# A change to a kernel

A Trainium2 kernel in raw Bass. Each change is traced through the code before it is run; then its result is given, and at the end why.

## The inputs

From the reference program:

~~~python
D_MODEL = 1024
BATCH = 1
SEQ = 512
DEPTH = 1
DEC_BATCH = 8
DEC_SEQ = 1
PAST_LEN = 2048
PAGE_SIZE = 128
N_HEADS = 16
HEAD_DIM = 64
N_KV_HEADS = 4
GROUP = N_HEADS // N_KV_HEADS
WINDOW = 128
BLOCK = 128
ROPE_THETA = 500000.0
ROPE_DIM = HEAD_DIM // 4
Q_WIDTH = N_HEADS * HEAD_DIM
KV_WIDTH = N_KV_HEADS * HEAD_DIM
POOL_WINDOWS = (2, 4, 8, 16)
POOL_GROUPS = 4
POOL_WIDTH = D_MODEL // 2
POOL_GROUP_DIM = POOL_WIDTH // POOL_GROUPS
POOL_STATE = max(POOL_WINDOWS) - 1
N_MEM = 256
MEM_HEADS = 4
MEM_HEAD_DIM = 64
MEM_WIDTH = MEM_HEADS * MEM_HEAD_DIM
N_BRANCHES = 3
IN_SIZES = (Q_WIDTH, KV_WIDTH, KV_WIDTH, POOL_WIDTH, MEM_WIDTH, N_BRANCHES * D_MODEL)
IN_WIDTH = sum(IN_SIZES)
N_EXPERT_GROUPS = 4
EXPERTS_PER_GROUP = 4
N_EXPERTS = N_EXPERT_GROUPS * EXPERTS_PER_GROUP
TOP_K_INNER = 2
D_EXPERT = 512
ALPHA = (2.0 * DEPTH) ** 0.25
BETA = (8.0 * DEPTH) ** -0.25
LN_EPS = 1e-5
kernel_name = 'hybrid_swa_pool_memxattn_hmoe_step'
~~~

The reference program's inputs, by name, type and shape:

~~~text
x_prompt: float32 [1, 512, 1024]
x_sample: float32 [8, 1, 1024]
cache_win_k: float32 [1, 8, 128, 4, 64]
cache_win_v: float32 [1, 8, 128, 4, 64]
state_pool: float32 [1, 8, 15, 512]
cache_mem_k: float32 [1, 8, 256, 4, 64]
cache_mem_v: float32 [1, 8, 256, 4, 64]
mem_prompt: float32 [1, 256, 1024]
w_in: float32 [1, 1024, 5376]
sinks: float32 [1, 16]
w_pool_mix: float32 [1, 4, 128, 128]
pool_scale: float32 [1, 512]
w_mem_k: float32 [1, 1024, 256]
w_mem_v: float32 [1, 1024, 256]
w_branch_a: float32 [1, 1024, 1024]
w_branch_b: float32 [1, 512, 1024]
w_branch_c: float32 [1, 256, 1024]
w_out: float32 [1, 1024, 1024]
ln1_g: float32 [1, 1024]
ln1_b: float32 [1, 1024]
w_group: float32 [1, 1024, 4]
b_group: float32 [1, 4]
w_router: float32 [1, 1024, 4, 4]
b_router: float32 [1, 4, 4]
w_gate: float32 [1, 16, 1024, 512]
w_up: float32 [1, 16, 1024, 512]
w_down: float32 [1, 16, 512, 1024]
ln2_g: float32 [1, 1024]
ln2_b: float32 [1, 1024]
~~~

## The kernel

This version passes the check below. Parts that the changes do not touch are left out, as marked.

~~~python
from contextlib import ExitStack
import concourse.bass as bass
from concourse import mybir
F32 = mybir.dt.float32
F32R = mybir.dt.float32r
I32 = mybir.dt.int32
ALU = mybir.AluOpType
ACT = mybir.ActivationFunctionType
AX = mybir.AxisListType
P = 128
D = 1024
KD = D // P
SEQ, NS = 512, 8
T = SEQ + NS
TH = T // 2
TT = 5
TR = T // TT
NB = SEQ // P
HD, NH, NKV, GRP = 64, 16, 4, 4
# ... lines 20 to 22 left out
PST = 15
NG, EG = 4, 4
NE = NG * EG
DE = 512
CAP = P
NOVER = 8
ALPHA = 2.0 ** 0.25
EPS = 1e-5
# ... lines 31 to 36 left out
MPW = MT // 2 * P
PW = 2048
C_ID, C_ROT, C_COS, C_SIN, C_MASK = 0, 128, 256, 776, 1296
C_POOL, C_UP, C_ONE, C_I4, C_I16, C_B1, C_TOK, C_BM, C_I8, C_END = (
    1552, 1616, 1720, 1848, 1852, 1868, 1884, 1889, 1897, 1905)
NCH = NE + NOVER
G_LT, G_BK, G_CH, G_ROW, G_END = 0, 256, 272, 272 + NCH + 1, 272 + NCH + 1 + CAP
Q_SINK, Q_SINKR, Q_PSC, Q_BIAS, Q_END = 0, 16, 17, 21, 41
def decoder_step(nc, a, o):
    ctx = ExitStack()
    with ctx:
        def sem(name):
            return ctx.enter_context(nc.semaphore(name))
        def at(name, offset, shape, dt=F32):
            return nc.alloc_sbuf_tensor_at(name, shape, dt, offset=offset)
        RING, X, Z, OAL = 16512, 74880, 109120, 142400
        OB, OC, ML, CON, PRM, VV, TAIL = 159040, 175680, 184000, 200640, 208320, 211200, 222464
        SL = MPW * 4
# ... lines 55 to 62 left out
        mhi = at("mhi", Z, [P, 8, T], F32R)
# ... lines 64 to 68 left out
        mlo = at("mlo", ML, [P, 8, T], F32R)
        con = at("con", CON, [P, C_END])
        prm = at("prm", PRM, [P, Q_END])
        wmix = at("wmix", PRM + 192, [P, 4, P])
        wrt = at("wrt", PRM + 192 + 2048, [P, KD, 20])
# ... lines 74 to 110 left out
        wohi = at("wohi", X, [P, KD, D], F32R)
        wolo = at("wolo", OAL, [P, KD, D], F32R)
        hall = at("hall", RING + 2 * SL, [TR, TT, D])
        xrow = [at(f"xrow{s}", RING + 2 * SL + 20480 + s * 4096, [TR, D]) for s in range(2)]
        ht = at("ht", RING + 2 * SL + 28672, [P, KD, TR])
        lng = at("lng", VV, [P, D])
        lnb = at("lnb", VV + 4096, [P, D])
# ... lines 118 to 146 stand in the diff
        dest = at("dest", K0 + 288, [P, NCH], I32)
        wslot = at("wslot", K0 + 384, [P, NCH])
        spare = at("spare", K0 + 480, [P, NCH])
        prow = at("prow", K0 + 576, [P, 1])
# ... lines 151 to 156 stand in the diff
            [RING + SL, RING, HALL + 20480, VV, HALL, HALL + MR] + [X + s * MR for s in range(6)])]
        assert (ZP + 3 + 2 * KD) % 2 == 1
        ehi = [at(f"ehi{s}", X + (6 + s) * MR, [P, PW], F32R) for s in range(3)]
# ... lines 160 to 173 left out
        ps = ctx.enter_context(nc.psum_tensor("ps", [P, 8, 512], F32))
        h_dram = nc.dram_tensor("h_dram", (T, D), F32, kind="Internal").ap()
        f_dram = nc.dram_tensor("f_dram", (T + P, D), F32, kind="Internal").ap()
        ident = con[:, C_ID:C_ID + P]
        upper = con[0:TR, C_UP:C_UP + TR]
        ones = con[0:TR, C_ONE:C_ONE + P]
        id_in, con_in, x_in, m_in = sem("id_in"), sem("con_in"), sem("x_in"), sem("m_in")
# ... lines 181 to 198 left out
        qs_ok, kt_ps, kt_ok, ks_ps = sem("qs_ok"), sem("kt_ps"), sem("kt_ok"), sem("ks_ps")
        sw_ps, sw_act, sw_dve = sem("sw_ps"), sem("sw_act"), sem("sw_dve")
# ... lines 201 to 206 stand in the diff
        ht_ps, ht_out, lg_ps, lg_out = sem("ht_ps"), sem("ht_out"), sem("lg_ps"), sem("lg_out")
        rc_in, rd, gd_ok, dist_ok, r_exp, both_ok, rank_ps, list_ok, over_ok = (sem(n) for n in (
            "rc_in", "rd", "gd_ok", "dist_ok", "r_exp", "both_ok", "rank_ps", "list_ok", "over_ok"))
        slot_ps, slot_ok, wslot_ok = sem("slot_ps"), sem("slot_ok"), sem("wslot_ok")
        eraw_in = [sem(f"eraw_in{s}") for s in range(ER)]
        ehi_ok, elo_ok, e_used = sem("ehi_ok"), sem("elo_ok"), sem("e_used")
        slc_seen = sem("slc_seen")
        slc_ok, xet_ps, xet_hi, xet_lo = (sem(n) for n in ("slc_ok", "xet_ps", "xet_hi", "xet_lo"))
        xe_in, y_sent = [sem(f"xe_in{q}") for q in range(2)], sem("y_sent")
# ... lines 216 to 240 left out
        def both_dims(src, n):
            return src.rearrange("p (a n) -> p a n", a=1).broadcast_to([TR, TT, n])
# ... lines 243 to 246 left out
        block = ctx.enter_context(nc.Block())
        @block.sync
        def _(sp):
# ... lines 250 to 262 left out
            sp.dma_start(con[:, P:C_END], a["consts"][:, P:C_END]).then_inc(con_in, 16)
# ... lines 264 to 269 stand in the diff
            with sp.Fori(1, ZP // 2) as i:
# ... lines 271 to 330 left out
            def expert_piece(n, s, src, first=False):
                if not first:
                    sp.wait_ge(ehi_ok, n + 1 - ER)
                    sp.wait_ge(elo_ok, n + 1 - ER)
                sp.dma_start(eraw[s][:, :], src).then_inc(eraw_in[s], 16)
            wg = a["w_gate"].rearrange("e (p h k) n -> e h p (k n)", h=2, k=4)
            wu = a["w_up"].rearrange("e (p h k) n -> e h p (k n)", h=2, k=4)
            wd = a["w_down"].rearrange("e (p h k) n -> e h p (k n)", h=2, k=2)
            def of(w, e, h):
                return w[bass.ds(e, 1), h].rearrange("a p n -> (a p) n")
            for n in range(2):
# ... lines 342 to 365 stand in the diff
                expert_piece(14 + n, 2 + n, wd[1, n])
# ... lines 367 to 406 left out
        def _(ac):
# ... lines 408 to 447 left out
            def mixed(g):
                ac.wait_ge(mix_ps, g + 1)
                ac.activation(halves(obhi[:, g, :]), pair(g % 2), ACT.Identity,
                              scale=prm[:, Q_PSC + g:Q_PSC + g + 1]).then_inc(mix_hi, 1)
            def memt(k):
# ... lines 453 to 459 stand in the diff
                for k in range(2):
# ... lines 461 to 573 left out
            def wo_split(j):
                n = N_O + j
                split(n, n % 2, PW, 16 * (n // 2 + 1), True,
                      out=wohi[:, 2 * j:2 * j + 2, :].rearrange("p k n -> p (k n)"))
# ... lines 578 to 593 left out
            merge(KD - 1, False)
# ... lines 595 to 616 stand in the diff
                    ac.wait_ge(e_used, n - 2)
                ac.activation(ehi[s % 3][:, :], eraw[s][:, :], ACT.Copy).then_inc(ehi_ok, 1)
# ... lines 619 to 634 left out
            def expert(i, odd, y=True, more=True):
# ... lines 636 to 646 left out
                if more:
# ... lines 648 to 660 stand in the diff
            esplit(4, 4, 16)
            esplit(5, 5, 16)
# ... lines 663 to 674 left out
                y_copy(NE - 2 + q, q, 6 * NE - 2 + 2 * q, 16 * (NE - 3 + q))
# ... lines 676 to 681 stand in the diff
                        xet(c)
# ... lines 683 to 701 left out
        def _(pe):
# ... lines 703 to 752 left out
            for g in range(4):
                for u in range(4):
# ... lines 755 to 761 stand in the diff
# ... lines 762 to 987 left out
            for g, (kind, b, h) in enumerate(groups):
# ... lines 989 to 1022 left out
# ... lines 1023 to 1068 stand in the diff
            for u in range(TT):
                last = pe.matmul(ps[0:TR, 7, (u + 1) * NE:(TT + 1) * NE].rearrange("p (t n) -> p t n", n=NE),
# ... lines 1071 to 1084 stand in the diff
                pe.wait_ge(xe_in[q], arrived)
# ... lines 1086 to 1148 left out
            expert(NE // 2 - 1, 1, more=False)
            hidt(NE - 1)
            down(NE - 1, 6 * NE - 2, (1, 2))
# ... lines 1152 to 1157 stand in the diff
# ... lines 1158 to 1165 left out
        def _(ve):
# ... lines 1167 to 1178 left out
            for k in range(KD):
# ... lines 1180 to 1182 left out
                ve.tensor_tensor(xlo[:, k * T:k * T + SEQ], ps[:, 4 + k % 4, :], xhi[:, k * T:k * T + SEQ].bitcast(F32),
                                 ALU.subtract).then_inc(xt_lo, 1)
            split(1, 1, PW, True)
            with ve.Fori(0, ZP // 2 - 1) as i:
# ... lines 1187 to 1193 stand in the diff
                ve.scalar_tensor_tensor(halves(oblo[:, k, :]), pair(k % 2), prm[:, Q_PSC + k:Q_PSC + k + 1],
                                        halves(obhi[:, k, :].bitcast(F32)), ALU.mult, ALU.subtract).then_inc(mix_lo, 1)
# ... lines 1196 to 1369 left out
            def wo_split(j):
                n = N_O + j
                split(n, n % 2, PW, True, out=wolo[:, 2 * j:2 * j + 2, :].rearrange("p k n -> p (k n)"),
                      hi=wohi[:, 2 * j:2 * j + 2, :].rearrange("p k n -> p (k n)"))
            def merge(i, more, first=False):
# ... lines 1375 to 1379 left out
                ve.tensor_tensor(halves(mval[:, :]), pair(0), halves(gate[0][:, :]), ALU.mult).then_inc(m_step, 1)
                if not more:
# ... lines 1382 to 1387 stand in the diff
                ve.wait_ge(gate_out, 3 * i + 3)
                ve.tensor_tensor(halves(gate[2][:, :]), pair(2), halves(gate[2][:, :]), ALU.mult).then_inc(m_step, 1)
                ve.wait_ge(m_step, 4 * i + 4)
# ... lines 1391 to 1393 left out
                ve.wait_ge(m_hi, i + 1)
                ve.tensor_tensor(mlo[:, bass.ds(i, 1), :].rearrange("p a c -> p (a c)"), mval[:, :],
# ... lines 1396 to 1406 stand in the diff
                ve.wait_ge(step, k + 2)
                ve.bn_aggr(ls[:, 12:14], ls[:, 0:12]).then_inc(step, 1)
                ve.wait_ge(step, k + 3)
                ve.tensor_scalar(ls[:, 14:15], ls[:, 13:14], EPS, None, ALU.add).then_inc(step, 1)
            def factor(n, ls, step, k):
                if n:
                    ve.wait_ge(step, k + n)
                if n == 0:
                    ve.reciprocal(ls[:, 16:17], ls[:, 15:16]).then_inc(step, 1)
                elif n == 1:
                    ve.tensor_scalar(ls[:, 17:18], ls[:, 16:17], ls[:, 16:17], ls[:, 14:15], ALU.mult, ALU.mult)\
                      .then_inc(step, 1)
                elif n == 2:
                    ve.tensor_scalar(ls[:, 19:20], ls[:, 17:18], -0.5, 1.5, ALU.mult, ALU.add).then_inc(step, 1)
                elif n == 3:
                    ve.tensor_scalar(ls[:, 18:19], ls[:, 19:20], ls[:, 16:17], None, ALU.mult).then_inc(step, 1)
# ... lines 1423 to 1464 stand in the diff
            link(ve.scalar_tensor_tensor(gk[:, :, :], gk[:, :, :], 100.0, i4, ALU.mult, ALU.add))
            link(ve.tensor_reduce(gi[:, :], gk[:, :, :], AX.X, ALU.min))
# ... lines 1467 to 1470 left out
            def best(value, index, onehot):
# ... lines 1472 to 1474 left out
                link(ve.tensor_reduce(index[:, :], cd[:, :, :], AX.X, ALU.min))
                link(ve.tensor_tensor(onehot, i16, over(index, NE), ALU.is_equal))
            best(m1, i1, picks[:, 0])
# ... lines 1478 to 1543 stand in the diff
                                 xethi[:, :, :].rearrange("p (a k) c -> p a (k c)", a=2).bitcast(F32), ALU.subtract)\
# ... lines 1545 to 1578 left out
            esplit(4, 4)
            esplit(5, 5)
# ... lines 1581 to 1586 stand in the diff
            expert(NE // 2 - 1, 0)
            expert(NE // 2 - 1, 1, False)
            hidt(NE - 1)
# ... lines 1590 to 1595 stand in the diff
                        xet(c)
# ... lines 1597 to 1641 left out
        def _(gp):
            gp.memset(xhi[:, KD * T:XPAD].bitcast(F32), 0.0).then_inc(pad_zero, 1)
            gp.memset(xlo[:, KD * T:XPAD].bitcast(F32), 0.0).then_inc(pad_zero, 1)
            gp.memset(kodd[:, :, :], 0.0).then_inc(pads, 1)
# ... lines 1646 to 1652 stand in the diff
            gp.wait_ge(st_out, 1)
            count = [0]
            def link(ins):
                count[0] += 1
                ins.then_inc(pool_step, 1)
                gp.wait_ge(pool_step, count[0])
# ... lines 1659 to 1710 left out
            def gather(c):
                q = c % 2
# ... lines 1713 to 1718 stand in the diff
                gp.sem_inc(slc_seen, 1)
# ... lines 1720 to 1736 left out
# ... lines 1737 to 1742 stand in the diff
                        gp.wait_ge(xe_in[0], 16 * j + 16 * (NE // 2))
# ... lines 1744 to 1766 left out
    half = HD // 8
# ... lines 1768 to 1859 left out
    for name, shape in outs.items():
# ... lines 1861 to 1864 left out
~~~

## The check

Each version is built for the chip and then run in the instruction-level simulator with its race detector on. The run must end, and the outputs must be finite and agree with the reference within bounds. A version can fail by a data race, a semaphore race, a deadlock, NaN or inf, wrong values, a read of memory that it has not written, or a refusal by the build. The simulator fills memory that was never written with NaN and refuses most reads of bytes that still belong to an earlier tile. The race detector takes semaphore waits and drains, with what follows from them, as order. Queue order serves between TensorE's matmuls and transposes, except in the row-tile case below; on another engine it does not order a compute instruction's write after an earlier compute instruction's read, whatever the distance. It also counts as data races, when nothing orders them, two engines on one PSUM bank and 32-partition quadrant, reads included; two matmuls from different row tiles of one tiling mode into one bank and quadrant; and two Pool instructions in which different Q7 cores both read or both write the same 16 partitions, the cores being counted from each operand's start partition. A wait on an engine's compute instruction covers its earlier compute instructions. Most reads of SBUF or PSUM bytes last written under another tensor's name are refused, padding included.

## Change 1, to the kernel above

~~~diff
--- before.py
+++ after.py
@@ -118,29 +118,33 @@
         lstat = [at(f"lstat{s}", VV + 8192 + s * 128, [P, 32]) for s in range(2)]
         R0 = ML
         K0 = VV + 8448
+        K1 = TAIL + 5120
+        gb16 = at("gb16", TAIL, [2 * KD, P])
+        wgb = at("wgb", K1, [P, 2, KD, 20])
+        brow = at("brow", K1 + 1280, [P, 20])
+        l1stat = [at(f"l1stat{t}", TAIL + t * 96, [P, 24]) for t in range(TT)]
         def rt(name, k, shape, dt=F32):
             return at(name, R0 + k * 320, shape, dt)
-        lg = at("lg", R0, [TR, TT, 20])
+        lg = at("lg", TAIL + 512, [TR, TT, 20])
         gm, gd, gs = rt("gm", 2, [TR, TT]), rt("gd", 3, [TR, TT, 4]), rt("gs", 4, [TR, TT])
         gi, gk = rt("gi", 5, [TR, TT]), rt("gk", 6, [TR, TT, 4])
         em, cd = rt("em", 7, [TR, TT, NE]), rt("cd", 8, [TR, TT, NE])
-        picks = at("picks", R0 + 9 * 320, [TR, 2, TT, NE])
+        picks = at("picks", K1, [TR, 2, TT, NE])
+        rankc = at("rankc", K1 + 640, [TR, TT, NE])
+        tokm = at("tokm", K1 + 1152, [TR, 2, TT])
         both = rt("both", 11, [TR, TT, NE])
         m1, m2, i1, i2 = (rt(n, 12 + k, [TR, TT]) for k, n in enumerate(("m1", "m2", "i1", "i2")))
         w12 = at("w12", K0, [TR, 2, TT])
-        rankb, past = rt("rankb", 16, [TR, TT, NE]), rt("past", 17, [TR, TT, NE])
         picked = at("picked", R0 + 18 * 320, [TR, 2, TT, NE])
         slotf = rt("slotf", 20, [TR, 2, TT])
-        nfull, place = rt("nfull", 21, [TR, 2, TT]), rt("place", 22, [TR, 2, TT])
-        oc, excl, base2, incl = (rt(n, 23 + k, [TR, NE]) for k, n in enumerate(("oc", "excl", "base2", "incl")))
-        ocl = at("ocl", R0 + 27 * 320, [TR, NE, NE])
-        ovf, ovi = rt("ovf", 31, [TR, 8, NE]), at("ovi", R0 + 33 * 320, [TR, 8])
+        oc, excl, incl = (at(n, K1 + 960 + 64 * i, [TR, NE]) for i, n in enumerate(("oc", "excl", "incl")))
+        tots = at("tots", K1 + 1200, [TR, NE])
+        ltri = at("ltri", TAIL + 4096, [TR, NE, NE])
+        ocl = at("ocl", K0 + 1216, [TR, NE, NE])
+        ovf, ovi = at("ovf", K0 + 1216, [TR, 8, NE]), at("ovi", K1 + 1264, [TR, 8])
         rcon = at("rcon", R0 + 34 * 320, [P, G_END])
-        atleast = at("atleast", R0 + 40 * 320, [TR, 2, TT, NCH + 1])
-        chunk = at("chunk", R0 + 44 * 320, [TR, 2, TT, NCH])
-        chunkr = at("chunkr", R0 + 47 * 320, [TR, 2, TT, NCH], F32R)
-        chunkw = at("chunkw", R0 + 40 * 320, [TR, 2, TT, NCH])
-        tokm = at("tokm", R0 + 50 * 320, [TR, 2, TT])
+        chunkr = at("chunkr", R0 + 47 * 320, [TR, 2, TT, NE], F32R)
+        chunkw = at("chunkw", R0 + 40 * 320, [TR, 2, TT, NE])
         rowhot = at("rowhot", TAIL, [TR, 2, TT, CAP], F32R)
         ove = at("ove", K0 + 128, [P, 16], I32)
         slots = at("slots", K0 + 192, [P, NCH], I32)
@@ -151,6 +155,13 @@
         pdiag = at("pdiag", K0 + 640, [P, P])
         eone = at("eone", K0 + 1152, [P, 1])
         MR = 8192
+        B0 = RING + 2 * SL
+        brank, bchunk, bpick = (at(n, B0 + 5120 + 320 * i, [TR, TT, NE]) for i, n in enumerate(("brank", "bchunk", "bpick")))
+        bpicked = at("bpicked", B0 + 6400, [TR, 2, TT, NE])
+        bplace, bidx = (at(n, B0 + 7040 + 64 * i, [TR, 2, TT]) for i, n in enumerate(("bplace", "bidx")))
+        bhot = at("bhot", B0, [TR, 2, TT, CAP], F32R)
+        bon, bonw = (at(n, B0 + 7168 + 320 * i, [TR, 2, TT, NOVER]) for i, n in enumerate(("bon", "bonw")))
+        bonr = at("bonr", B0 + 7808, [TR, 2, TT, NOVER], F32R)
         HALL = RING + 2 * SL
         ER = 12
         eraw = [at(f"eraw{s}", offset, [P, PW]) for s, offset in enumerate(
@@ -201,6 +212,7 @@
         sm_ps, sm_act, sm_dve = sem("sm_ps"), sem("sm_act"), sem("sm_dve")
         prod_ps, gate_out, m_step, m_val, m_hi, m_lo = (sem(n) for n in (
             "prod_ps", "gate_out", "m_step", "m_val", "m_hi", "m_lo"))
+        fold_ps, fold_ok = sem("fold_ps"), sem("fold_ok")
         ln_in, xrow_in = sem("ln_in"), [sem(f"xrow_in{s}") for s in range(2)]
         h_ps, h_sum, h_stat, h_root, h_fac, h_nrm, h_gain, h_done, h_last, h_sent = (sem(n) for n in (
             "h_ps", "h_sum", "h_stat", "h_root", "h_fac", "h_nrm", "h_gain", "h_done", "h_last", "h_sent"))
@@ -264,6 +276,8 @@
             sp.dma_start(prm[:, :], a["params"]).then_inc(con_in, 16)
             sp.dma_start(wmix[:, :, :], a["w_pool_mix"].rearrange("g c d -> c g d")).then_inc(con_in, 16)
             sp.dma_start(wrt[:, :, :], a["w_route"]).then_inc(con_in, 16)
+            for n, w in enumerate(("ln1_g", "ln1_b")):
+                sp.dma_start(gb16[KD * n:KD * n + KD, :], a[w].rearrange("a (k p) -> (a k) p", p=P)).then_inc(con_in, 16)
             sp.wait_ge(xt_lo, KD + 1)
             sp.wait_ge(xt_hi, KD + 1)
             sp.dma_start(pstate[:, :], a["state_pool"].rearrange("b r c -> (b r) c")).then_inc(st_in, 16)
@@ -342,24 +356,23 @@
                 sp.wait_ge(hi_split, N_O + 3 + n)
                 sp.wait_ge(lo_split, N_O + 3 + n)
                 expert_piece(n, n, wg[0, n], True)
-            sp.wait_ge(h_sum, TT)
+            sp.wait_ge(h_sum, TT + 1)
+            sp.dma_start(rcon[:, :], a["route_consts"]).then_inc(rc_in, 16)
             expert_piece(2, 2, wu[0, 0], True)
-            sp.dma_start(rcon[:, :], a["route_consts"]).then_inc(rc_in, 16)
             for n in range(2):
                 expert_piece(6 + n, 6 + n, wu[1, n], True)
+            expert_piece(8, 8, wd[0, 0], True)
             sp.wait_ge(h_done, TT - 1)
             sp.wait_ge(h_last, 2)
+            sp.wait_ge(h_sent, 16 * TT)
             expert_piece(3, 3, wu[0, 1], True)
-            sp.wait_ge(lg_ps, TT)
-            sp.wait_ge(h_sent, 16 * TT)
+            sp.wait_ge(xe_in[0], 16)
             for n in range(2):
                 expert_piece(4 + n, 4 + n, wg[1, n], True)
-            for n in range(2):
-                expert_piece(8 + n, 8 + n, wd[0, n], True)
+            expert_piece(9, 9, wd[0, 1], True)
             expert_piece(10, 10, wg[2, 0], True)
-            sp.wait_ge(slc_seen, 2)
+            expert_piece(11, 11, wg[2, 1], True)
             sp.dma_start(f_dram[0:T, :], h_dram).then_inc(f_init, 16)
-            expert_piece(11, 11, wg[2, 1], True)
             for n in range(2):
                 expert_piece(12 + n, n, wu[2, n])
             for n in range(2):
@@ -453,7 +466,7 @@
                 ac.wait_ge(xt_ps, KD + 2 + k)
                 ac.activation(mthi[:, 2 * k:2 * k + 2, :], ps[:, 4 + k, :].rearrange("p (k m) -> p k m", k=2),
                               ACT.Copy).then_inc(xt_hi, 1)
-            ac.wait_ge(con_in, 64)
+            ac.wait_ge(con_in, 96)
             for n in range(2):
                 for k in range(2):
                     mixed(2 * n + k)
@@ -595,22 +608,31 @@
             wo_split(2)
             wo_split(3)
             def turned(t):
-                ac.wait_ge(ht_ps, t + 1)
-                if t:
+                if t < TT - 1:
+                    ac.wait_ge(ht_ps, t + 1)
+                    if t:
+                        ac.wait_ge(lg_ps, t)
+                    ac.activation(ht[:, :, :].rearrange("p (a k) c -> p a (k c)", a=2), ps[:, 4:6, 0:4 * TR], ACT.Copy)\
+                      .then_inc(ht_out, 1)
+                else:
                     ac.wait_ge(lg_ps, t)
-                ac.activation(ht[:, :, :].rearrange("p (a k) c -> p a (k c)", a=2), ps[:, 4:6, 0:4 * TR], ACT.Copy)\
-                  .then_inc(ht_out, 1)
+                    for q in range(2):
+                        ac.wait_ge(ht_ps, t + q + 1)
+                        ac.activation(ht[:, 4 * q:4 * q + 4, :].rearrange("p k c -> p (k c)"), ps[:, 4 + q, 0:4 * TR],
+                                      ACT.Copy).then_inc(ht_out, 1)
+            def rooted(t):
+                ac.wait_ge(h_stat, 4 * t + 4)
+                ac.activation(l1stat[t][0:TR, 15:16], l1stat[t][0:TR, 14:15], ACT.Sqrt).then_inc(h_root, 1)
             for t in range(TT):
-                ls = lstat[t % 2][0:TR]
-                ac.wait_ge(h_stat, 4 * t + 4)
-                ac.activation(ls[:, 15:16], ls[:, 14:15], ACT.Sqrt).then_inc(h_root, 1)
+                ls = l1stat[t][0:TR]
+                if t < TT - 1:
+                    rooted(t)
+                turned(t)
+                if t == TT - 1:
+                    rooted(t)
                 ac.wait_ge(h_fac, 5 * t + 5)
                 ac.activation(hall[:, t, :], hall[:, t, :], ACT.Identity, bias=ls[:, 20:21], scale=ls[:, 18:19])\
                   .then_inc(h_nrm, 1)
-                if t == 0:
-                    continue
-                turned(t - 1)
-            turned(TT - 1)
             def esplit(n, s, arrived, first=False):
                 ac.wait_ge(eraw_in[s], arrived)
                 if not first:
@@ -648,13 +670,15 @@
                     xet(e + 1)
                 piece(e, 4)
                 piece(e, 5)
-            ac.wait_ge(h_ps, TT)
-            for n in range(3):
-                esplit(n, n, 16, True)
+            ac.wait_ge(h_ps, TT + 1)
+            esplit(0, 0, 16, True)
+            esplit(1, 1, 16, True)
             ac.wait_ge(gd_ok, 1)
             ac.activation(gd[:, :, :], gd[:, :, :], ACT.Exp).then_inc(r_exp, 1)
             ac.wait_ge(dist_ok, 1)
             ac.activation(m2[:, :], m2[:, :], ACT.Exp).then_inc(r_exp, 1)
+            ac.activation(eone[:, :], con[:, C_ONE:C_ONE + 1], ACT.Sigmoid)
+            esplit(2, 2, 16, True)
             xet(0)
             esplit(3, 3, 16)
             gated(0, 2)
@@ -676,6 +700,7 @@
             ac.wait_ge(over_ok, 1)
             n_over = ac.value_load(ove[0:1, 8:9], min_val=0, max_val=NOVER)
             with ac.If(n_over > 0):
+                ac.wait_ge(wslot_ok, 2)
                 with ac.Fori(0, NOVER) as j:
                     with ac.If(j < n_over):
                         n, c = 6 * j + 6 * NE, j + NE
@@ -755,7 +780,7 @@
                     last = pe.transpose(ps[:, 4 + g, u * P:u * P + P],
                                         mtok[:, u % 2, (2 * g + u // 2) * P:(2 * g + u // 2) * P + P], ident)
                 last.then_inc(xt_ps, 1)
-            pe.wait_ge(con_in, 64)
+            pe.wait_ge(con_in, 96)
             for g in range(4):
                 pe.wait_ge(pooled_in, g + 1)
                 if g < 2:
@@ -1023,46 +1048,94 @@
                 last.then_inc(o_ps, 1)
                 sample(g)
             merge(0, range(2, 6), True)
+            pe.wait_ge(con_in, 96)
+            pe.wait_ge(sw_act, 4)
+            pe.wait_ge(sw_dve, 12)
+            pe.transpose(ps[:, 7, 0:2 * KD], gb16[:, :], ident[0:2 * KD, 0:2 * KD]).then_inc(fold_ps, 1)
             with pe.Fori(1, KD) as i:
                 merge(i)
+            pe.wait_ge(fold_ok, 2)
+            for k in range(KD):
+                last = pe.matmul(ps[:, 7, 64:104].rearrange("p (u n) -> p u n", u=2), con[:, C_ONE:C_ONE + P],
+                                 wgb[:, :, k, :], start=k == 0, stop=k == KD - 1)
+            last.then_inc(fold_ps, 1)
+            def block(t, k):
+                for h in range(2):
+                    out = ps[0:TR, 2 * (t % 2) + h, :]
+                    mt = slice(t * TR, t * TR + TR)
+                    pe.matmul(out, mhi[:, k, mt], wohi[:, k, h * 512:h * 512 + 512], start=k == 0, stop=False)
+                    pe.matmul(out, mlo[:, k, mt], wohi[:, k, h * 512:h * 512 + 512], start=False, stop=False)
+                    last = pe.matmul(out, mhi[:, k, mt], wolo[:, k, h * 512:h * 512 + 512], start=False,
+                                     stop=k == KD - 1)
+                if k == KD - 1:
+                    last.then_inc(h_ps, 1)
             def project(t):
-                if t >= 2:
-                    pe.wait_ge(h_sum, t - 1)
+                pe.wait_ge(h_sum, t - 1)
                 for k in range(KD):
-                    if t == 0:
+                    block(t, k)
+            def first_two():
+                pe.wait_ge(m_hi, KD - 1)
+                pe.wait_ge(m_lo, KD - 1)
+                for k in range(KD):
+                    if k % 2 == 0:
                         pe.wait_ge(lo_split, N_O + k // 2 + 1)
-                    for h in range(2):
-                        out = ps[0:TR, 2 * (t % 2) + h, :]
-                        mt = slice(t * TR, t * TR + TR)
+                    if k == KD - 1:
+                        pe.wait_ge(m_hi, KD)
+                        pe.wait_ge(m_lo, KD)
+                    for t in range(2):
+                        if k == 0:
+                            pe.wait_ge(m_step, 4 * (KD - 1) + 1 + t)
+                        block(t, k)
+            def halves_of_last():
+                t = TT - 1
+                mt = slice(t * TR, t * TR + TR)
+                pe.wait_ge(h_sum, t - 1)
+                for h in range(2):
+                    out = ps[0:TR, 2 * (t % 2) + h, :]
+                    for k in range(KD):
+                        if h == 1 and k == KD - 3:
+                            logits(t - 1)
+                            turn(t, 0)
                         pe.matmul(out, mhi[:, k, mt], wohi[:, k, h * 512:h * 512 + 512], start=k == 0, stop=False)
                         pe.matmul(out, mlo[:, k, mt], wohi[:, k, h * 512:h * 512 + 512], start=False, stop=False)
                         last = pe.matmul(out, mhi[:, k, mt], wolo[:, k, h * 512:h * 512 + 512], start=False,
                                          stop=k == KD - 1)
-                last.then_inc(h_ps, 1)
-            def route(t):
-                if t < TT - 1:
-                    pe.wait_ge(h_done, t + 1)
+                    last.then_inc(h_ps, 1)
+                    if h == 0:
+                        logits(t - 2)
+                        turn(t - 1)
+            def turn(t, half=None):
+                if half is None:
+                    pe.wait_ge(h_sum, t + 1)
                 else:
-                    pe.wait_ge(h_last, 2)
+                    pe.wait_ge(h_sum, t + half + 1)
                 if t:
                     pe.wait_ge(ht_out, t)
-                for k in range(KD):
+                for k in range(KD) if half is None else range(4 * half, 4 * half + 4):
                     last = pe.transpose(ps[:, 4 + k // 4, (k % 4) * TR:(k % 4) * TR + TR],
                                         hall[:, t, k * P:k * P + P], ident[0:TR, 0:TR])
                 last.then_inc(ht_ps, 1)
+            def logits(t):
+                if t == 0:
+                    pe.wait_ge(fold_ok, 4)
                 pe.wait_ge(ht_out, t + 1)
                 for k in range(KD):
+                    if t == TT - 1 and k == 4:
+                        pe.wait_ge(ht_out, TT + 1)
                     last = pe.matmul(ps[0:TR, 6, t * 20:t * 20 + 20], ht[:, k, :], wrt[:, k, :],
                                      start=k == 0, stop=k == KD - 1)
                 last.then_inc(lg_ps, 1)
-            pe.wait_ge(m_hi, KD)
-            pe.wait_ge(m_lo, KD)
-            project(0)
-            project(1)
-            for t in range(TT):
-                if t + 2 < TT:
-                    project(t + 2)
-                route(t)
+            first_two()
+            turn(0)
+            project(2)
+            logits(0)
+            turn(1)
+            project(3)
+            logits(1)
+            turn(2)
+            halves_of_last()
+            turn(TT - 1, 1)
+            logits(TT - 1)
             pe.wait_ge(both_ok, 1)
             flat = both[:, :, :].rearrange("p t n -> p (t n)")
             pe.matmul(ps[0:TR, 7, 0:TT * NE], upper, flat, start=True, stop=False, skip_group_check=True)
@@ -1071,14 +1144,15 @@
                                  ones[:, 0:TR], both[:, u:u + 1, :].broadcast_to([TR, TT - u, NE]),
                                  start=False, stop=u == TT - 1, skip_group_check=True)
             last.then_inc(rank_ps, 1)
-            pe.wait_ge(list_ok, 2)
             for n in range(2 * TT):
-                last = pe.matmul(ps[:, 6, P:P + NCH], rowhot[:, n // TT, n % TT, :], chunkr[:, n // TT, n % TT, :],
+                if n % TT == 0:
+                    pe.wait_ge(list_ok, n // TT + 1)
+                last = pe.matmul(ps[:, 6, P:P + NE], rowhot[:, n // TT, n % TT, :], chunkr[:, n // TT, n % TT, :],
                                  start=n == 0, stop=n == 2 * TT - 1)
             last.then_inc(slot_ps, 1)
             pe.wait_ge(list_ok, 3)
             for n in range(2 * TT):
-                last = pe.matmul(ps[:, 7, P:P + NCH], rowhot[:, n // TT, n % TT, :].bitcast(F32),
+                last = pe.matmul(ps[:, 7, P:P + NE], rowhot[:, n // TT, n % TT, :].bitcast(F32),
                                  chunkw[:, n // TT, n % TT, :], start=n == 0, stop=n == 2 * TT - 1)
             last.then_inc(slot_ps, 1)
             def xet(c, q, arrived, first=False):
@@ -1152,6 +1226,16 @@
             pe.wait_ge(over_ok, 1)
             n_over = pe.value_load(ove[0:1, 8:9], min_val=0, max_val=NOVER)
             with pe.If(n_over > 0):
+                pe.matmul(ps[:, 7, 3 * P:4 * P], con[:, C_ONE:C_ONE + P], pdiag[:, :], start=True, stop=True)\
+                  .then_inc(slot_ps, 1)
+                pe.wait_ge(list_ok, 4)
+                for n in range(2 * TT):
+                    pe.matmul(ps[:, 7, P:P + NOVER], bhot[:, n // TT, n % TT, :], bonr[:, n // TT, n % TT, :],
+                              start=n == 0, stop=n == 2 * TT - 1)
+                for n in range(2 * TT):
+                    last = pe.matmul(ps[:, 7, 2 * P:2 * P + NOVER], bhot[:, n // TT, n % TT, :].bitcast(F32),
+                                     bonw[:, n // TT, n % TT, :], start=n == 0, stop=n == 2 * TT - 1)
+                last.then_inc(slot_ps, 1)
                 with pe.Fori(0, NOVER) as j:
                     with pe.If(j < n_over):
                         n, c = 6 * j + 6 * NE, j + NE
@@ -1187,7 +1271,7 @@
                 for j in range(2):
                     split(2 * i + j + 2, j, PW)
             split(N_V, 0, PW)
-            ve.wait_ge(con_in, 64)
+            ve.wait_ge(con_in, 96)
             ve.tensor_scalar(nsink[:, :], prm[:, 0:17], -1.0, None, ALU.mult).then_inc(prep, 1)
             for k in range(4):
                 ve.wait_ge(mix_hi, k + 1)
@@ -1382,6 +1466,8 @@
                     wo_split(0)
                 ve.wait_ge(prod_ps, 5 * i + 5)
                 ve.tensor_tensor(halves(gate[1][:, :]), pair(1), halves(gate[1][:, :]), ALU.mult).then_inc(m_step, 1)
+                if not more:
+                    wo_split(1)
                 ve.wait_ge(m_step, 4 * i + 2)
                 ve.tensor_tensor(mval[:, :], mval[:, :], gate[1][:, :], ALU.add).then_inc(m_step, 1)
                 ve.wait_ge(piece_used, 2 * i + N_G + 2)
@@ -1396,11 +1482,20 @@
                                  mhi[:, bass.ds(i, 1), :].rearrange("p a c -> p (a c)").bitcast(F32),
                                  ALU.subtract).then_inc(m_lo, 1)
             merge(0, True, True)
+            ve.wait_ge(fold_ps, 1)
+            for n in range(2):
+                ve.tensor_tensor(wgb[:, n, :, :], wrt[:, :, :],
+                                 ps[:, 7, KD * n:KD * n + KD].rearrange("p (k a) -> p k a", a=1).broadcast_to([P, KD, 20]),
+                                 ALU.mult).then_inc(fold_ok, 1)
             with ve.Fori(1, KD - 1) as i:
                 merge(i, True)
             merge(KD - 1, False)
-            for j in range(1, 4):
+            for j in range(2, 4):
                 wo_split(j)
+            ve.wait_ge(fold_ps, 2)
+            ve.scalar_tensor_tensor(wrt[:, :, :], ps[:, 7, 64:84].rearrange("p (a n) -> p a n", a=1).broadcast_to([P, KD, 20]),
+                                    -1.0 / D, wgb[:, 0, :, :], ALU.mult, ALU.add).then_inc(fold_ok, 1)
+            ve.tensor_tensor(brow[:, :], ps[:, 7, 84:104], prm[:, Q_BIAS:Q_BIAS + 20], ALU.add).then_inc(fold_ok, 1)
             def spread(x, ls, step, k):
                 for h in range(2):
                     ve.bn_stats(ls[:, 6 * h:6 * h + 6], x[:, 512 * h:512 * h + 512]).then_inc(step, 1)
@@ -1423,42 +1518,67 @@
                 else:
                     ve.tensor_scalar(ls[:, 20:21], ls[:, 12:13], ls[:, 18:19], -1.0, ALU.mult, ALU.mult)\
                       .then_inc(step, 1)
-            for t in range(TT):
-                ve.wait_ge(xrow_in[t % 2], 16 * (t // 2 + 1) + 16 * (t == TT - 1))
+            count = [0]
+            def link(ins):
+                count[0] += 1
+                ins.then_inc(rd, 1)
+                ve.wait_ge(rd, count[0])
+            def logit(t):
+                ve.wait_ge(lg_ps, t + 1)
+                if t == TT - 1:
+                    ve.wait_ge(h_fac, 5 * t + 4)
+                count[0] += 1
+                ve.scalar_tensor_tensor(lg[:, t, :], ps[0:TR, 6, 20 * t:20 * t + 20], l1stat[t][0:TR, 18:19], brow[0:TR, :],
+                                        ALU.mult, ALU.add).then_inc(rd, 1)
+            def summed(t, cols):
+                ve.scalar_tensor_tensor(hall[:, t, cols], xrow[t % 2][:, cols], ALPHA,
+                                        ps[0:TR, 2 * (t % 2):2 * (t % 2) + 2, :].rearrange("p a n -> p (a n)")[:, cols],
+                                        ALU.mult, ALU.add).then_inc(h_sum, 1)
+            def stats(x, ls, h):
+                ve.bn_stats(ls[:, 6 * h:6 * h + 6], x[:, 512 * h:512 * h + 512]).then_inc(h_stat, 1)
+            for t in range(TT - 1):
+                ve.wait_ge(xrow_in[t % 2], 16 * (t // 2 + 1))
                 ve.wait_ge(h_ps, t + 1)
-                ve.scalar_tensor_tensor(hall[:, t, :], xrow[t % 2][:, :], ALPHA,
-                                        ps[0:TR, 2 * (t % 2):2 * (t % 2) + 2, :].rearrange("p a n -> p (a n)"),
-                                        ALU.mult, ALU.add).then_inc(h_sum, 1)
+                summed(t, slice(0, D))
+                if t == 0:
+                    for c in range(2):
+                        ve.tensor_scalar(tokm[:, c, :], con[0:TR, C_TOK:C_TOK + TT], float(-T), None, ALU.add)
                 ve.wait_ge(h_sum, t + 1)
-                if t >= 2:
-                    ve.wait_ge(h_nrm, t - 1)
-                spread(hall[:, t, :], lstat[t % 2][0:TR], h_stat, 4 * t)
+                spread(hall[:, t, :], l1stat[t][0:TR], h_stat, 4 * t)
                 ve.wait_ge(h_root, t + 1)
                 for n in range(5):
-                    factor(n, lstat[t % 2][0:TR], h_fac, 5 * t)
-            x = hall[:, TT - 1, :]
-            ve.wait_ge(ln_in, 32)
-            ve.wait_ge(h_nrm, TT)
-            ve.tensor_tensor(x, x, lng[0:TR, :], ALU.mult).then_inc(h_last, 1)
-            ve.wait_ge(h_last, 1)
-            ve.tensor_tensor(x, x, lnb[0:TR, :], ALU.add).then_inc(h_last, 1)
+                    factor(n, l1stat[t][0:TR], h_fac, 5 * t)
+            t = TT - 1
+            x, ls = hall[:, t, :], l1stat[t][0:TR]
+            ve.wait_ge(xrow_in[t % 2], 16 * (t // 2 + 1) + 16)
+            for h in range(2):
+                ve.wait_ge(h_ps, t + h + 1)
+                summed(t, slice(512 * h, 512 * h + 512))
+                ve.wait_ge(h_sum, t + h + 1)
+                stats(x, ls, h)
+                if h == 0:
+                    for n in range(TT - 2):
+                        logit(n)
+            ve.wait_ge(h_stat, 4 * t + 2)
+            ve.bn_aggr(ls[:, 12:14], ls[:, 0:12]).then_inc(h_stat, 1)
+            ve.wait_ge(h_stat, 4 * t + 3)
+            ve.tensor_scalar(ls[:, 14:15], ls[:, 13:14], EPS, None, ALU.add).then_inc(h_stat, 1)
+            logit(TT - 2)
+            ve.wait_ge(h_root, t + 1)
+            for n in range(4):
+                factor(n, ls, h_fac, 5 * t)
+            factor(4, ls, h_fac, 5 * t)
+            logit(TT - 1)
+            ve.wait_ge(rd, count[0])
             def esplit(n, s, first=False):
                 ve.wait_ge(ehi_ok, n + 1)
                 if not first:
                     ve.wait_ge(e_used, n - 2)
                 ve.tensor_tensor(elo[s % 3][:, :], eraw[s][:, :], ehi[s % 3][:, :].bitcast(F32), ALU.subtract)\
                   .then_inc(elo_ok, 1)
-            count = [0]
-            def link(ins):
-                count[0] += 1
-                ins.then_inc(rd, 1)
-                ve.wait_ge(rd, count[0])
             def over(x, n):
                 return x[:, :].rearrange("p (t a) -> p t a", a=1).broadcast_to([TR, TT, n])
             i4, i16 = both_dims(con[0:TR, C_I4:C_I4 + 4], 4), both_dims(con[0:TR, C_I16:C_I16 + 16], 16)
-            ve.wait_ge(lg_ps, TT)
-            link(ve.tensor_tensor(lg[:, :, :], ps[0:TR, 6, 0:20 * TT].rearrange("p (t n) -> p t n", t=TT),
-                                  both_dims(prm[0:TR, Q_BIAS:Q_BIAS + 20], 20), ALU.add))
             link(ve.tensor_reduce(gm[:, :], lg[:, :, 0:4], AX.X, ALU.max))
             ve.tensor_tensor(gd[:, :, :], lg[:, :, 0:4], over(gm, 4), ALU.subtract).then_inc(gd_ok, 1)
             link(ve.tensor_tensor(gk[:, :, :], lg[:, :, 0:4], over(gm, 4), ALU.is_lt))
@@ -1478,66 +1598,93 @@
             link(ve.scalar_tensor_tensor(em[:, :, :], picks[:, 0], NEG, em[:, :, :], ALU.mult, ALU.add))
             best(m2, i2, picks[:, 1])
             ve.tensor_tensor(both[:, :, :], picks[:, 0], picks[:, 1], ALU.add).then_inc(both_ok, 1)
+            ve.wait_ge(ln_in, 32)
+            ve.wait_ge(h_nrm, TT)
+            ve.tensor_tensor(x, x, lng[0:TR, :], ALU.mult).then_inc(h_last, 1)
+            ve.wait_ge(h_last, 1)
+            ve.tensor_tensor(x, x, lnb[0:TR, :], ALU.add).then_inc(h_last, 1)
+            def wider(x, n):
+                return x.rearrange("p c (t a) -> p c t a", a=1).broadcast_to([TR, x.shape[1], TT, n])
+            def along(x, n, c=2):
+                return x.rearrange("p (c t n) -> p c t n", c=1, t=1).broadcast_to([TR, c, TT, n])
+            def twice(x):
+                return x[:, :, :].rearrange("p (a t) n -> p a t n", a=1).broadcast_to([TR, 2, TT, NE])
+            ve.wait_ge(rank_ps, 1)
+            rank = ps[0:TR, 7, 0:TT * NE].rearrange("p (t n) -> p t n", t=TT)
+            total = ps[0:TR, 7, TT * NE:TT * NE + NE]
+            link(ve.tensor_tensor(picked[:, :, :, :], picks[:, :, :, :],
+                                  rank.rearrange("p (a t) n -> p a t n", a=1).broadcast_to([TR, 2, TT, NE]), ALU.mult))
+            link(ve.tensor_reduce(slotf[:, :, :], picked[:, :, :, :], AX.X, ALU.add))
+            ve.tensor_tensor(chunkr[:, :, :, :], picks[:, :, :, :], wider(tokm[:, :, :], NE), ALU.mult)
+            ve.wait_ge(rc_in, 16)
+            row = rcon[0:TR, G_ROW:G_ROW + CAP]
+            for c in range(2):
+                ve.tensor_tensor(rowhot[:, c:c + 1, :, :], along(row, CAP, 1), wider(slotf[:, c:c + 1, :], CAP),
+                                 ALU.is_equal).then_inc(list_ok, 1)
             ve.tensor_tensor(m2[:, :], m2[:, :], m1[:, :], ALU.subtract).then_inc(dist_ok, 1)
-            esplit(0, 0, True)
-            ve.wait_ge(rc_in, 16)
-            for c in range(2):
-                ve.tensor_scalar(tokm[:, c, :], con[0:TR, C_TOK:C_TOK + TT], float(-T), None, ALU.add)
-            ve.tensor_tensor(pdiag[:, :], ident, rcon[:, G_ROW:G_ROW + CAP], ALU.mult)
+            link(ve.tensor_tensor(pdiag[:, :], ident, rcon[:, G_ROW:G_ROW + CAP], ALU.mult))
+            ve.tensor_reduce(prow[:, :], pdiag[:, :], AX.X, ALU.add)
+            ve.wait_ge(slot_ps, 1)
+            found = ps[:, 6, P:P + NE]
+            ve.tensor_scalar(slots[:, 0:NE], found, -1.0, float(T), ALU.min, ALU.add).then_inc(slot_ok, 1)
+            link(ve.tensor_scalar(spare[:, 0:NE], found, 0.0, prow[:, 0:1], ALU.is_ge, ALU.mult))
+            ve.scalar_tensor_tensor(dest[:, 0:NE], found, float(T), spare[:, 0:NE], ALU.add, ALU.add).then_inc(slot_ok, 1)
             ve.wait_ge(r_exp, 2)
             link(ve.tensor_reduce(gs[:, :], gd[:, :, :], AX.X, ALU.add))
             link(ve.tensor_scalar(m1[:, :], m2[:, :], 1.0, ALPHA, ALU.add, ALU.mult))
             link(ve.tensor_tensor(m1[:, :], m1[:, :], gs[:, :], ALU.mult))
-            ve.wait_ge(rank_ps, 1)
-            rank = ps[0:TR, 7, 0:TT * NE].rearrange("p (t n) -> p t n", t=TT)
-            total = ps[0:TR, 7, TT * NE:TT * NE + NE]
-            ve.reciprocal(w12[:, 0, :], m1[:, :])
-            ve.tensor_reduce(prow[:, :], pdiag[:, :], AX.X, ALU.add)
-            ve.tensor_tensor(rankb[:, :, :], rank, both_dims(con[0:TR, C_B1:C_B1 + NE], NE), ALU.add)
-            link(ve.tensor_scalar(oc[:, :], total, float(CAP), None, ALU.is_gt))
-            for m in range(2, TT):
-                link(ve.scalar_tensor_tensor(oc[:, :], total, float(CAP * m), oc[:, :], ALU.is_gt, ALU.add))
-            link(ve.tensor_tensor(ocl[:, :, :], oc[:, :].rearrange("p (a e) -> p a e", a=1).broadcast_to([TR, NE, NE]),
-                                  rcon[0:TR, G_LT:G_LT + NE * NE].rearrange("p (a e) -> p a e", a=NE), ALU.mult))
-            link(ve.tensor_reduce(excl[:, :], ocl[:, :, :], AX.X, ALU.add))
-            link(ve.scalar_tensor_tensor(base2[:, :], excl[:, :], float(CAP), rcon[0:TR, G_BK:G_BK + NE],
-                                         ALU.mult, ALU.add))
-            link(ve.scalar_tensor_tensor(past[:, :, :], rank, float(CAP), both_dims(base2[0:TR, :], NE),
-                                         ALU.is_ge, ALU.mult))
-            link(ve.tensor_tensor(past[:, :, :], past[:, :, :], rankb[:, :, :], ALU.add))
-            link(ve.tensor_tensor(picked[:, :, :, :], picks[:, :, :, :],
-                                  past[:, :, :].rearrange("p (a t) n -> p a t n", a=1).broadcast_to([TR, 2, TT, NE]),
-                                  ALU.mult))
-            link(ve.tensor_reduce(slotf[:, :, :], picked[:, :, :, :], AX.X, ALU.add))
-            def wider(x, n):
-                return x[:, :, :].rearrange("p c (t a) -> p c t a", a=1).broadcast_to([TR, 2, TT, n])
-            def along(x, n):
-                return x.rearrange("p (c t n) -> p c t n", c=1, t=1).broadcast_to([TR, 2, TT, n])
-            link(ve.tensor_tensor(atleast[:, :, :, :], wider(slotf, NCH + 1), along(rcon[0:TR, G_CH:G_CH + NCH + 1], NCH + 1),
-                                  ALU.is_ge))
-            link(ve.tensor_reduce(nfull[:, :, :], atleast[:, :, :, 1:NCH + 1], AX.X, ALU.add))
-            link(ve.scalar_tensor_tensor(place[:, :, :], nfull[:, :, :], -float(CAP), slotf[:, :, :], ALU.mult, ALU.add))
-            ve.tensor_tensor(rowhot[:, :, :, :], along(rcon[0:TR, G_ROW:G_ROW + CAP], CAP), wider(place, CAP),
-                             ALU.is_equal).then_inc(list_ok, 1)
-            link(ve.tensor_tensor(chunk[:, :, :, :], atleast[:, :, :, 0:NCH], atleast[:, :, :, 1:NCH + 1], ALU.subtract))
-            ve.tensor_tensor(chunkr[:, :, :, :], chunk[:, :, :, :], wider(tokm, NCH), ALU.mult).then_inc(list_ok, 1)
+            link(ve.reciprocal(w12[:, 0, :], m1[:, :]))
             link(ve.tensor_tensor(w12[:, 1, :], m2[:, :], w12[:, 0, :], ALU.mult))
-            ve.tensor_tensor(chunkw[:, :, :, :], chunk[:, :, :, :], wider(w12, NCH), ALU.mult).then_inc(list_ok, 1)
-            ve.wait_ge(slot_ps, 1)
-            found = ps[:, 6, P:P + NCH]
-            ve.tensor_scalar(slots[:, :], found, -1.0, float(T), ALU.min, ALU.add).then_inc(slot_ok, 1)
-            link(ve.tensor_scalar(spare[:, :], found, 0.0, prow[:, 0:1], ALU.is_ge, ALU.mult))
-            ve.scalar_tensor_tensor(dest[:, :], found, float(T), spare[:, :], ALU.add, ALU.add).then_inc(slot_ok, 1)
+            ve.tensor_tensor(chunkw[:, :, :, :], picks[:, :, :, :], wider(w12[:, :, :], NE), ALU.mult).then_inc(list_ok, 1)
+            ve.tensor_copy(rankc[:, :, :], rank)
+            ve.tensor_copy(tots[:, :], total)
+            esplit(0, 0, True)
+            ve.wait_ge(slot_ps, 2)
+            ve.tensor_copy(wslot[:, 0:NE], ps[:, 7, P:P + NE]).then_inc(wslot_ok, 1)
+            link(ve.tensor_copy(ltri[:, :, :], rcon[0:TR, G_LT:G_LT + NE * NE].rearrange("p (a e) -> p a e", a=NE)))
             esplit(1, 1, True)
-            ve.wait_ge(slot_ps, 2)
-            ve.tensor_copy(wslot[:, :], ps[:, 7, P:P + NCH]).then_inc(wslot_ok, 1)
             esplit(2, 2, True)
-            link(ve.tensor_tensor(incl[:, :], excl[:, :], oc[:, :], ALU.add))
-            link(ve.tensor_tensor(ovf[:, :, :], con[0:TR, C_I8:C_I8 + 8].rearrange("p (j a) -> p j a", a=1).broadcast_to([TR, 8, NE]),
-                                  incl[:, :].rearrange("p (a e) -> p a e", a=1).broadcast_to([TR, 8, NE]), ALU.is_ge))
-            link(ve.tensor_reduce(ovi[:, :], ovf[:, :, :], AX.X, ALU.add))
-            link(ve.tensor_scalar(ove[0:TR, 0:8], ovi[:, :], float(NE - 1), None, ALU.min))
-            ve.tensor_copy(ove[0:TR, 8:9], incl[:, NE - 1:NE]).then_inc(over_ok, 1)
+            def overflow_count():
+                link(ve.tensor_scalar(oc[:, :], tots[:, :], float(CAP), None, ALU.is_gt))
+                for m in range(2, TT):
+                    link(ve.scalar_tensor_tensor(oc[:, :], tots[:, :], float(CAP * m), oc[:, :], ALU.is_gt, ALU.add))
+                link(ve.tensor_tensor(ocl[:, :, :], oc[:, :].rearrange("p (a e) -> p a e", a=1).broadcast_to([TR, NE, NE]),
+                                      ltri[:, :, :], ALU.mult))
+                link(ve.tensor_reduce(excl[:, :], ocl[:, :, :], AX.X, ALU.add))
+                link(ve.tensor_tensor(incl[:, :], excl[:, :], oc[:, :], ALU.add))
+                link(ve.tensor_tensor(ovf[:, :, :],
+                                      con[0:TR, C_I8:C_I8 + 8].rearrange("p (j a) -> p j a", a=1).broadcast_to([TR, 8, NE]),
+                                      incl[:, :].rearrange("p (a e) -> p a e", a=1).broadcast_to([TR, 8, NE]), ALU.is_ge))
+                link(ve.tensor_reduce(ovi[:, :], ovf[:, :, :], AX.X, ALU.add))
+                link(ve.tensor_scalar(ove[0:TR, 0:8], ovi[:, :], float(NE - 1), None, ALU.min))
+                ve.tensor_copy(ove[0:TR, 8:9], incl[:, NE - 1:NE]).then_inc(over_ok, 1)
+            def overflow_lists():
+                link(ve.tensor_scalar(bchunk[:, :, :], rankc[:, :, :], float(CAP), None, ALU.is_ge))
+                for m in range(2, TT):
+                    link(ve.scalar_tensor_tensor(bchunk[:, :, :], rankc[:, :, :], float(CAP * m), bchunk[:, :, :], ALU.is_ge,
+                                                 ALU.add))
+                link(ve.scalar_tensor_tensor(brank[:, :, :], bchunk[:, :, :], float(-CAP), rankc[:, :, :], ALU.mult, ALU.add))
+                link(ve.tensor_tensor(bpicked[:, :, :, :], picks[:, :, :, :], twice(brank), ALU.mult))
+                link(ve.tensor_reduce(bplace[:, :, :], bpicked[:, :, :, :], AX.X, ALU.add))
+                link(ve.tensor_tensor(bpick[:, :, :], bchunk[:, :, :],
+                                      excl[:, :].rearrange("p (t n) -> p t n", t=1).broadcast_to([TR, TT, NE]), ALU.add))
+                link(ve.scalar_tensor_tensor(bpick[:, :, :], bchunk[:, :, :], 1.0, bpick[:, :, :], ALU.is_ge, ALU.mult))
+                link(ve.tensor_tensor(bpicked[:, :, :, :], picks[:, :, :, :], twice(bpick), ALU.mult))
+                link(ve.tensor_reduce(bidx[:, :, :], bpicked[:, :, :, :], AX.X, ALU.add))
+                link(ve.tensor_scalar(bidx[:, :, :], bidx[:, :, :], -1.0, None, ALU.add))
+                link(ve.tensor_tensor(bon[:, :, :, :], along(con[0:TR, C_I8:C_I8 + NOVER], NOVER), wider(bidx[:, :, :], NOVER),
+                                      ALU.is_equal))
+                ve.tensor_tensor(bonr[:, :, :, :], bon[:, :, :, :], wider(tokm[:, :, :], NOVER), ALU.mult)
+                ve.tensor_tensor(bonw[:, :, :, :], bon[:, :, :, :], wider(w12[:, :, :], NOVER), ALU.mult)
+                ve.wait_ge(slot_ps, 3)
+                ve.tensor_tensor(bhot[:, :, :, :], along(ps[0:TR, 7, 3 * P:4 * P], CAP), wider(bplace[:, :, :], CAP),
+                                 ALU.is_equal).then_inc(list_ok, 1)
+                ve.wait_ge(slot_ps, 4)
+                found, cols = ps[:, 7, P:P + NOVER], slice(NE, NCH)
+                ve.tensor_scalar(slots[:, cols], found, -1.0, float(T), ALU.min, ALU.add)
+                ve.tensor_copy(wslot[:, cols], ps[:, 7, 2 * P:2 * P + NOVER]).then_inc(wslot_ok, 1)
+                link(ve.tensor_scalar(spare[:, cols], found, 0.0, prow[:, 0:1], ALU.is_ge, ALU.mult))
+                ve.scalar_tensor_tensor(dest[:, cols], found, float(T), spare[:, cols], ALU.add, ALU.add).then_inc(slot_ok, 1)
             def xet(c):
                 ve.wait_ge(xet_hi, c + 1)
                 ve.tensor_tensor(xetlo[:, :, :].rearrange("p (a k) c -> p a (k c)", a=2), ps[:, 4:6, :],
@@ -1581,6 +1728,7 @@
             hidden(0, 4, True)
             xet(1)
             expert(0, 1)
+            overflow_count()
             with ve.Fori(1, NE // 2 - 1) as i:
                 expert(i, 0)
                 expert(i, 1)
@@ -1590,6 +1738,7 @@
             ve.wait_ge(over_ok, 1)
             n_over = ve.value_load(ove[0:1, 8:9], min_val=0, max_val=NOVER)
             with ve.If(n_over > 0):
+                overflow_lists()
                 with ve.Fori(0, NOVER) as j:
                     with ve.If(j < n_over):
                         n, c = 6 * j + 6 * NE, j + NE
@@ -1646,7 +1795,7 @@
             gp.memset(qsp[:, :, :, :, :], 0.0)
             gp.memset(cqp[:, :, :, :], 0.0).then_inc(pads, 1)
             gp.memset(mkt[:, :, :], 0.0).then_inc(pads, 1)
-            gp.wait_ge(con_in, 64)
+            gp.wait_ge(con_in, 96)
             gp.wait_ge(xt_hi, KD + 1)
             gp.wait_ge(xt_lo, KD + 1)
             gp.wait_ge(z_out, ZU + 4)
@@ -1713,6 +1862,8 @@
                 if c >= 2:
                     gp.wait_ge(xe_in[q], 16 * (c // 2))
                     gp.wait_ge(xet_ps, c - 1)
+                if c == 1:
+                    gp.wait_ge(xe_in[0], 16)
                 gp.indirect_dma_start(out=xe[q][:, :], out_offset=None, in_=h_dram,
                                       in_offset=bass.IndirectOffsetOnAxis(ap=slots[:, c:c + 1], axis=0))\
                   .then_inc(xe_in[q], 16)
@@ -1737,6 +1888,7 @@
             gp.wait_ge(over_ok, 1)
             n_over = gp.value_load(ove[0:1, 8:9], min_val=0, max_val=NOVER)
             with gp.If(n_over > 0):
+                gp.wait_ge(slot_ok, 3)
                 with gp.Fori(0, NOVER) as j:
                     with gp.If(j < n_over):
                         c = j + NE
~~~

### Trace

1. Hunks in order.
- Buffers: `gb16`, `l1stat`, `lg`, `ltri` go to TAIL; `wgb`, `brow`, `picks`, `rankc`, `tokm`, `tots`, `oc/excl/incl`, `ovi` to K1; `b*` buffers to B0; `chunkr`/`chunkw` shrink to NE columns.
- Semaphores: `fold_ps`, `fold_ok` are new.
- Sync: two `con_in` loads, so 64 becomes 96; expert pieces reordered, with waits `h_sum, TT + 1` and `xe_in[0], 16`.
- ScalarE: `turned`/`rooted` reordered; expert splits reordered; overflow waits for `wslot_ok, 2`.
- TensorE: fold matmuls in bank 7, `first_two`, `halves_of_last`, `turn`, `logits` (bank 6), slot lists, overflow lists.
- VectorE: `wo_split(1)` moved, fold arithmetic, per-tile `logit(t)` reads of bank 6, new routing chain, `rankc`/`tots` copies from bank 7, overflow functions.
- GpSimd: waits only.

2. Space. K1 = 222464 + 5120 = 227584, and `brow` ends at 227584 + 1360 = 228944. The partition holds 224 KiB = 229376 bytes, so 432 bytes remain. `ocl` ends at K0 + 2240 = 219648 + 2240 = 221888, below TAIL. It fits.

3. Overlaps in TAIL and K1.
- `gb16` (512 bytes) lies under `l1stat` (480 bytes). Its one reader is the transpose that raises `fold_ps` to 1, and VectorE waits for that before `l1stat` is written.
- `tokm` (K1 + 1152 to 1192) lies in `wgb[:, 1]`, read only by the fold matmuls; `ve.wait_ge(fold_ps, 2)` precedes it.
- `rowhot` covers `l1stat` and `lg`. ScalarE's last `l1stat` read is covered by `ve.wait_ge(h_nrm, TT)`, and the `lg` reads by the `link` waits.
- `ltri` covers the end of `rowhot`, and `ve.wait_ge(slot_ps, 2)` comes first.
All close.

4. Is the fold right? `gb16` row 8n+k holds elements 128k..128k+127, so its transpose puts element 128k+p at partition p, column 8n+k, as `wrt[:, k, :]` needs. Then `wrt` becomes gw − colsum/D and `brow` becomes b·w + bias. Each logit is multiplied by the inverse root, column 18, which equals (h − mean)·gw·rstd. The values agree. `logits(0)` waits `fold_ok, 4` (two for `wgb`, one `wrt`, one `brow`).

5. `con_in` gains 2 × 16, and five printed waits move to 96. This agrees.

6. `wo_split(1)` now runs on VectorE inside the last merge. It needs ScalarE's high split. ScalarE's place for it is in left-out lines, as are the banks that merge uses, so neither decides anything here.

7. Deadlock around the h tiles? TensorE order: `first_two`, turn 0, project 2, logits 0, turn 1, project 3, logits 1, turn 2, tile 4 half 0, logits 2, turn 3, five k of half 1, logits 3, turn(4, 0), the rest, turn(4, 1), logits 4.
- Tile 0: `h_ps` 1, `h_sum` 1, turn 0 gives `ht_ps` 1, ScalarE gives `ht_out` 1.
- Tile 2: project waits `h_sum` 1; turn 2 waits `h_sum` 3 and `ht_out` 2; `turned(2)` waits `ht_ps` 3 and `lg_ps` 2, raised by logits 1.
- Tile 4: half 0 gives `h_ps` 5 and half 1 gives 6; `h_sum` reaches 5 then 6; turn(4, 0) waits `h_sum` 5, turn(4, 1) waits 6; `turned(4)` gives `ht_out` 5 and 6; `rooted(4)` follows.
No cycle appears. The in-place normalisation of `hall` follows `turned(t)`, which waits for the transposes, so that also closes.

8. Does anything keep VectorE's early logit reads away from TensorE's later logit writes? TensorE writes `ps[0:TR, 6, t * 20:t * 20 + 20]`, bank 6, partitions 0 to 103, for every t. VectorE, in the last tile after half 0, runs `for n in range(TT - 2): logit(n)`, which reads `ps[0:TR, 6, 20 * t:20 * t + 20]` after `ve.wait_ge(lg_ps, t + 1)`.
 - `logit(0)` needs `lg_ps` 1, plus VectorE's earlier `h_ps` 5 and `h_sum` 5.
 - TensorE, right after raising `h_ps` to 5, runs `logits(t - 2)`, that is logits 2, into bank 6. Its only wait is `ht_out, 3`.
 - `ht_out` 3 comes from ScalarE's `turned(2)`, which waits `ht_ps` 3 and `lg_ps` 2. Neither depends on `logit(0)`.
 So `logit(0)` and `logit(1)` are unordered against logits 2. The columns differ, but bank and quadrants are the same.

9. Is a later link present? logits 3 waits `ht_out, 4`, from `turned(3)`, which needs `ht_ps` 4 and `lg_ps` 3; turn 3 needs `h_sum` 4. VectorE raises `h_sum` 4 before any `logit`. TensorE never waits on `rd`, which `logit` raises, before logits 4. So `logit(2)` against logits 3 is open too. For `logit(3)` against logits 4, turn(4, 1) waits `h_sum` 6, raised before `logit(3)`, so that pair is open as well. The Trainium skill's PSUM page says that a bank and quadrant touched by two engines collides even at disjoint columns, and that guarding goes by bank rather than address. The removed code read the logits in bank 6 once, after `ve.wait_ge(lg_ps, TT)`, when all the logit writes were done.

10. Bank 7 in the routing chain. `rank` and `total` are in `ps[0:TR, 7, 0:96]`. After `chunkw` raises `list_ok` to 3, VectorE issues `ve.tensor_copy(rankc[:, :, :], rank)` and `ve.tensor_copy(tots[:, :], total)`. TensorE, at `pe.wait_ge(list_ok, 3)`, then writes `ps[:, 7, P:P + NE]`. Nothing makes TensorE wait for the copies. This is a second open pair on one bank; the removed code read `rank` and `total` before `list_ok` was raised. Bank 6's `found` reads follow `slot_ps` 1, after the last bank-6 slot matmul, so those close.

11. Remaining places.
- The final `h_last` products on `hall` follow `h_nrm` 5, after all transposes.
- `list_ok` counts 1, 2 for `rowhot`, 3 for `chunkw`, 4 for `bhot`, agreeing with the waits.
- `slot_ps` 3 and 4 and `slot_ok` 3 arise only in the overflow branch, together with their waiters.
- New operands: at most one PSUM tensor input per VectorE instruction, and fp32r outputs go to SBUF. These are legal.

12. Weighing. Steps 8 and 9 are met first, step 10 follows. Both are missing orders whatever the timing, and a detector that, between two engines, takes only waits and drains, with what follows from them, as order will report them. No build fault or deadlock shows in the printed lines before them. The forecast is a data race: a bank conflict in bank 6 between `logits(t)` and `logit(n)`.

Verdict before the run: it fails with a data race (chance of passing: 5 in 100).

### Result

The version was refused by the build.

~~~text
AssertionError: SBUF tensor tots_151 offset=228784 not aligned to 32
  line 2014, in kernel: decoder_step(nc, a, o)
  line 141, in decoder_step: tots = at("tots", K1 + 1200, [TR, NE])
  line 51, in at: return nc.alloc_sbuf_tensor_at(name, shape, dt, offset=offset)
~~~

## Why change 1 failed

Another version passed the same check. Against the failing version (the hunks that bear on the fault; 4 others are left out):

~~~diff
--- before.py
+++ after.py
@@ -138,10 +138,10 @@
         picked = at("picked", R0 + 18 * 320, [TR, 2, TT, NE])
         slotf = rt("slotf", 20, [TR, 2, TT])
         oc, excl, incl = (at(n, K1 + 960 + 64 * i, [TR, NE]) for i, n in enumerate(("oc", "excl", "incl")))
-        tots = at("tots", K1 + 1200, [TR, NE])
+        tots = at("tots", K1 + 1216, [TR, NE])
         ltri = at("ltri", TAIL + 4096, [TR, NE, NE])
         ocl = at("ocl", K0 + 1216, [TR, NE, NE])
-        ovf, ovi = at("ovf", K0 + 1216, [TR, 8, NE]), at("ovi", K1 + 1264, [TR, 8])
+        ovf, ovi = at("ovf", K0 + 1216, [TR, 8, NE]), at("ovi", K1 + 1280, [TR, 8])
         rcon = at("rcon", R0 + 34 * 320, [P, G_END])
         chunkr = at("chunkr", R0 + 47 * 320, [TR, 2, TT, NE], F32R)
         chunkw = at("chunkw", R0 + 40 * 320, [TR, 2, TT, NE])
~~~

The build stops at `tots = at("tots", K1 + 1200, [TR, NE])`. The change sets `K1 = TAIL + 5120`, so K1 = 222464 + 5120 = 227584, which is 7112 × 32. Adding 1200 gives 228784, the offset in the message. It is 7149 × 32 + 16, so it misses a 32-byte boundary by 16.

The deciding rule comes from the message: `nc.alloc_sbuf_tensor_at` asserts that an explicit SBUF offset is a multiple of 32. The Trainium skill's SBUF page asks only that an operand start at a multiple of its element size, and 228784 is a multiple of 4. So the builder's rule is stricter than that page.

The same hunk holds a second breach, hidden behind the first: `ovi` at K1 + 1264 is 228848 = 7151 × 32 + 16. It would have been refused next (not run).

The repair moves `tots` to K1 + 1216 and `ovi` to K1 + 1280, that is 228800 = 7150 × 32 and 228864 = 7152 × 32. `tots` then ends where `ovi` begins, and `ovi` ends at 228896, below 229376. This cures the refusal.

On a chip. The build refuses this version, so no program exists and nothing reaches a chip.

The trace in hindsight. Step 2 checked only where buffers end (the partition's end, and `ocl` against TAIL) and closed with "It fits"; step 3 checked only overlaps. No step divided the new offsets by 32, and step 12 then said that no build fault shows in the printed lines. The offsets were printed: beside 960, 1152 and 1280, the additions 1200 and 1264 to K1 are the odd ones out, while the printed offsets after K0 (128, 192, 288, 384, 480, 576, 640, 1152, 1216) are all multiples of 32.

Step 3's "All close" also left out that `ovi` (K1 + 1264 to 1296) shares 16 bytes with `brow`. That closes, because `ve.wait_ge(rd, count[0])` after `logit(TT - 1)` covers the last read of `brow`, before `ovi` is written.

Step 5 miscounts: four printed waits move from 64 to 96, and the fifth wait for 96, before the transpose of `gb16`, is new. Nothing follows from this.

The bank 6 and bank 7 races of steps 8 to 10 were not run, since the build stopped first. The result neither confirms nor refutes them. The passing version cleared the race detector, but 4 of its hunks are not printed, so whether it keeps the lines of steps 8 to 10 cannot be told here. The verdict was right that the version fails and wrong about the kind of failure.

To carry over. When a change places SBUF tensors at hand-computed offsets through `nc.alloc_sbuf_tensor_at`, work out every new offset in bytes and test that it is a multiple of 32, besides checking overlap and the end of the partition; do this before tracing any order.
